# A change to a kernel

A Trainium2 kernel in raw Bass. Each change is traced through the code before it is run; then its result is given, and at the end why.

## The inputs

From the reference program:

~~~python
D_MODEL = 1024
BATCH = 1
SEQ = 2048
DEPTH = 2
DEC_BATCH = 8
DEC_SEQ = 8
PAST_LEN = 16384
PAGE_SIZE = 128
N_PAIRS = DEPTH // 2
GLA_HEADS = 4
GLA_DK = D_MODEL // 16
GLA_DV = D_MODEL // 8
GLA_RANK = 16
GLA_TAU = 16.0
RET_HEADS = 4
RET_DK = D_MODEL // 16
RET_DV = D_MODEL // 8
AB_CHUNK = 64
ROPE_BASE = 10000.0
GDN_HEADS = 8
GDN_DK = D_MODEL // 8
GDN_DV = D_MODEL // 8
CONV_W = 4
CONV_CH = GDN_HEADS * (2 * GDN_DK + GDN_DV)
GDN_CHUNK = 64
EPS = 1e-6
kernel_name = "hybrid_gla_retnet_gdn_adaln_step"
F32 = jnp.float32
_drawn_inputs = setup_inputs
def setup_inputs(seed: int = 0) -> dict:
    key = jax.random.key(seed)
    ks = jax.random.split(key, 24)
    nrm = jax.random.normal
    n_ab = 2 * GLA_HEADS * GLA_DK + 2 * GLA_HEADS * GLA_DV + GLA_RANK + 2 * RET_HEADS * RET_DK + 2 * RET_HEADS * RET_DV
    w_ab = GLA_HEADS * GLA_DV + RET_HEADS * RET_DV
    n_c = CONV_CH + GDN_HEADS * GDN_DV + 2 * GDN_HEADS
    w_c = GDN_HEADS * GDN_DV
    dt = jnp.exp(jax.random.uniform(ks[20], (N_PAIRS, GDN_HEADS), minval=np.log(1e-3), maxval=np.log(1e-1)))
    return {
        "x_prompt": nrm(ks[0], (BATCH, SEQ, D_MODEL), F32),
        "x_sample": nrm(ks[1], (DEC_BATCH, DEC_SEQ, D_MODEL), F32),
        "state_gla": 0.1 * nrm(ks[2], (N_PAIRS, DEC_BATCH, GLA_HEADS, GLA_DK, GLA_DV), F32),
        "state_ret": 0.1 * nrm(ks[3], (N_PAIRS, DEC_BATCH, RET_HEADS, RET_DK, RET_DV), F32),
        "state_delta": 0.1 * nrm(ks[4], (N_PAIRS, DEC_BATCH, GDN_HEADS, GDN_DK, GDN_DV), F32),
        "state_conv": nrm(ks[5], (N_PAIRS, DEC_BATCH, CONV_W - 1, CONV_CH), F32),
        "c_prompt": nrm(ks[6], (BATCH, D_MODEL), F32),
        "c_sample": nrm(ks[7], (DEC_BATCH, D_MODEL), F32),
        "w_ada": nrm(ks[8], (DEPTH, D_MODEL, 3 * D_MODEL), F32) * D_MODEL ** -0.5,
        "b_ada": 0.02 * nrm(ks[9], (DEPTH, 3 * D_MODEL), F32),
        "g_pre": 1.0 + 0.02 * nrm(ks[10], (DEPTH, D_MODEL), F32),
        "g_post": 1.0 + 0.02 * nrm(ks[11], (DEPTH, D_MODEL), F32),
        "w_in_ab": nrm(ks[12], (N_PAIRS, D_MODEL, n_ab), F32) * D_MODEL ** -0.5,
        "w_gla_gate_up": nrm(ks[13], (N_PAIRS, GLA_RANK, GLA_HEADS * GLA_DK), F32) * GLA_RANK ** -0.5,
        "b_gla_gate": 0.1 * nrm(ks[14], (N_PAIRS, GLA_HEADS * GLA_DK), F32),
        "g_norm_gla": 1.0 + 0.02 * nrm(ks[15], (N_PAIRS, GLA_DV), F32),
        "g_norm_ret": 1.0 + 0.02 * nrm(ks[16], (N_PAIRS, RET_DV), F32),
        "w_out_ab": nrm(ks[17], (N_PAIRS, w_ab, D_MODEL), F32) * w_ab ** -0.5,
        "w_in_c": nrm(ks[18], (N_PAIRS, D_MODEL, n_c), F32) * D_MODEL ** -0.5,
        "conv_c": nrm(ks[19], (N_PAIRS, CONV_W, CONV_CH), F32) * CONV_W ** -0.5,
        "a_log_c": jnp.log(jax.random.uniform(ks[21], (N_PAIRS, GDN_HEADS), minval=1.0, maxval=16.0)),
        "dt_bias_c": dt + jnp.log(-jnp.expm1(-dt)),
        "g_norm_c": 1.0 + 0.02 * nrm(ks[22], (N_PAIRS, GDN_DV), F32),
        "w_out_c": nrm(ks[23], (N_PAIRS, w_c, D_MODEL), F32) * w_c ** -0.5,
    }
def setup_inputs(seed=0):
    import zlib
    import numpy as np
    out = dict(_drawn_inputs(seed))
    spreads = {}
    factors = {'g_post': 3.959, 'g_norm_gla': 5.89, 'g_norm_ret': 5.768, 'g_norm_c': 7.105}
    for name, (base, spread) in spreads.items():
        noise = np.random.default_rng([zlib.crc32(name.encode()), seed]).standard_normal(out[name].shape)
        drawn = base * np.exp(spread * noise) if base else spread * noise
        out[name] = __import__('jax').numpy.asarray(drawn.astype(out[name].dtype))
    for name, factor in factors.items():
        out[name] = (out[name] * factor).astype(out[name].dtype)
    return out
~~~

## The kernel

This version passes the check below. Parts that the changes do not touch are left out, as marked.

~~~python
from contextlib import ExitStack
import numpy as np
import concourse.bass as bass
from concourse import mybir
F32 = mybir.dt.float32
BF16, F16 = mybir.dt.bfloat16, mybir.dt.float16
ALU = mybir.AluOpType
ACT = mybir.ActivationFunctionType
P = 128
D = 1024
KT = D // P
BLK = 512
TPB = BLK // P
NSEQ, LSEQ = 8, 8
NS = NSEQ * LSEQ
PAST = 16384
EPS = 1e-6
H = 8
DV = 128
DKA = 64
PAIRS = H // 2
TAU = 16.0
N_AB, N_C = 3088, 4112
CONV = 4
# ... lines 25 to 28 left out
def tables(seq):
# ... lines 30 to 35 left out
    same = (r // LSEQ == c // LSEQ) & (r < NS) & (c < NS)
# ... lines 37 to 52 left out
    head = np.stack([2 * g + i // DKA for g in range(2)], 1)
# ... lines 54 to 79 left out
class Phase:
# ... lines 81 to 83 left out
    def sb(self, name, shape, dt=F32):
        return self.stack.enter_context(self.nc.sbuf_tensor(f"{self.name}_{name}", shape, dt))
    def banks(self, names):
        return [self.stack.enter_context(self.nc.psum_tensor(f"{self.name}_{n}", [P, 512], F32)) for n in names]
# ... lines 88 to 97 left out
class Steps:
# ... lines 99 to 102 left out
    def link(self, ins, tick=None):
        ins.then_inc(self.sem, 1)
        self.k += 1
        self.eng.wait_ge(self.sem, self.base + self.k)
        if tick:
            self.eng.sem_inc(tick, 1)
    def close(self, per_turn):
        assert self.k == per_turn, (self.k, per_turn)
def wait(eng, sem, value):
    if not (isinstance(value, int) and value <= 0):
        eng.wait_ge(sem, value)
def wait_apart(eng, sem, value, tick):
    wait(eng, sem, value)
    eng.sem_inc(tick, 1)
def load_tables(eng, sem, dst, names, table_d):
    at = 0
    for n in names:
        c0, w = TABLE[n]
        eng.dma_start(dst[:, at:at + w], table_d[:, c0:c0 + w]).then_inc(sem, 16)
        at += w
def table_views(dst, names):
    at, out = 0, {}
# ... lines 125 to 134 left out
class Cond:
    RING, CH = 3, 6
# ... lines 137 to 139 left out
        self.ident, self.sel, self.sel_s = ident, sel, sel_s
# ... lines 141 to 143 left out
        self.small_in, self.mm, self.chain, self.mod_ready = s("c_small_in"), s("c_mm"), s("c_chain"), s("c_mod_ready")
# ... lines 145 to 149 left out
        src = self.io["w_ada"][self.layer].rearrange("(k p) n -> p k n", p=P)[:, :, n * 512:(n + 1) * 512]
# ... lines 151 to 158 left out
        before = [j for j in range(n) if self.psM[j] is self.psM[n]]
# ... lines 160 to 165 left out
    def add(self, dve, n):
        part, cols = self.mod[:, n * 512:(n + 1) * 512], slice((n % 2) * 512, (n % 2 + 1) * 512)
# ... lines 168 to 174 left out
        if n < 4:
            dve.scalar_tensor_tensor(part, part, 1.0, self.gpre[:, cols], ALU.add, ALU.mult).then_inc(self.mod_ready, 1)
        else:
            dve.tensor_tensor(part, part, self.gpost[:, cols], ALU.mult).then_inc(self.mod_ready, 1)
# ... lines 179 to 195 left out
    def gates(self, act):
        for j in range(4):
            act.wait_ge(self.spread, j + 1)
            dst, rows = (self.gp, P) if j < 2 else (self.gs, NS)
            act.activation(dst[:, (j % 2) * 512:(j % 2 + 1) * 512], self.psG[j][0:rows, :], ACT.Copy).then_inc(self.gate_ready, 1)
# ... lines 201 to 205 left out
class Prep:
    def __init__(self, nc, ph, layer, x_prompt, x_sample, modT, ident, nt, pst):
        self.nc, self.layer, self.xp, self.xs, self.modT, self.ident, self.nt = nc, layer, x_prompt, x_sample, modT, ident, nt
# ... lines 209 to 220 left out
        self.sq, self.msd, self.rsd, self.xnd, self.tr = s("square"), s("mean_square"), s("rstd"), s("normed"), s("x_turned")
# ... lines 222 to 225 left out
        src = self.xp[bass.ts(t, P), :] if n == P else self.xs
        sp.dma_start(self.x[par][0:n, :], src).then_inc(self.x_in[par], 16)
    def square(self, act, t, par, half, n, junk=None):
        act.wait_ge(self.x_in[par], 16 * (half + 1))
        if junk is None:
            wait(act, self.tr, t)
            junk = self.xn
        act.activation(junk[0:n, :], self.x[par][0:n, :], ACT.Square, accum_out=self.ss[0:n, par:par + 1]).then_inc(self.sq, 1)
    def first_square(self, act, t):
        self.square(act, t, t % 2, t // 2, P, self.room[:, 2 * t:2 * t + 2, :].rearrange("p k n -> p (k n)"))
    def rstd(self, pool, t, par, n):
        wait_apart(pool, self.sq, t + 1, self.tick)
# ... lines 238 to 240 left out
    def norm(self, dve, t, par, n):
        dve.wait_ge(self.rsd, t + 1)
        wait(dve, self.tr, t)
        dve.tensor_scalar(self.xn[0:n, :], self.x[par][0:n, :], self.rs[0:n, par:par + 1], None, ALU.mult).then_inc(self.xnd, 1)
    def turn(self, pe, t, n):
        pe.wait_ge(self.xnd, t + 1)
        wait(pe, self.hf_a, t)
        wait(pe, self.hf_v, t)
# ... lines 249 to 251 left out
    def raw_low(self, act, t):
        act.wait_ge(self.tr, t + 1)
        dst = self.room_next[:, 0:4, t * P:(t + 1) * P]
        act.activation(dst, self.pst[0][:].rearrange("p (k n) -> p k n", n=P), ACT.Copy).then_inc(self.hf_a, 1)
    def raw_high(self, dve, t):
        dve.wait_ge(self.tr, t + 1)
        dst = self.room_next[:, 4:8, t * P:(t + 1) * P]
        dve.tensor_copy(dst, self.pst[1][:].rearrange("p (k n) -> p k n", n=P)).then_inc(self.hf_v, 1)
    def first_low(self, act, modT_ready, m_a, m_v, hi):
# ... lines 261 to 267 left out
        def upper(k):
            act.wait_ge(m_v if k % 2 else m_a, k // 2 + 1)
            act.activation(self.h[0][:, k, :], raw[:, k, :], ACT.Copy).then_inc(hi, 1)
# ... lines 271 to 276 left out
        act.sem_inc(self.hi_done, TPB)
    def first_high(self, dve, modT_ready, m_v, hi, lo_p, lo_v):
# ... lines 279 to 293 left out
        dve.sem_inc(self.lo_done, TPB)
        dve.sem_inc(self.h_ready, 1)
# ... lines 296 to 299 left out
    def modulate_low(self, act, t):
        act.wait_ge(self.tr, t + 1)
        wait(act, self.lo_done, t)
# ... lines 303 to 307 left out
    def modulate_high(self, dve, t):
        dve.wait_ge(self.tr, t + 1)
        wait(dve, self.lo_done, t)
# ... lines 311 to 315 left out
    def modulate_sample(self, dve, chain, t):
        dve.wait_ge(self.tr, t + 1)
        wait(dve, self.lo_done, t)
        m = self.modT
        for k in range(KT):
            src = self.pst[k // 4][:, (k % 4) * P:(k % 4) * P + NS].rearrange("p (s l) -> p s l", l=LSEQ)
            dst = self.hf[:, k, 0:NS].rearrange("p (s l) -> p s l", l=LSEQ)
            last = dve.tensor_tensor(dst, src, bc(m[:, self.layer, 8 + k, 1:9].unsqueeze(2), [P, NSEQ, LSEQ]), ALU.mult)
        chain.link(last)
        for k in range(KT):
            dst = self.hf[:, k, 0:NS].rearrange("p (s l) -> p s l", l=LSEQ)
            last = dve.tensor_tensor(dst, dst, bc(m[:, self.layer, k, 1:9].unsqueeze(2), [P, NSEQ, LSEQ]), ALU.add)
        last.then_inc(self.hf_v, 1)
    def split_hi(self, act, t, low, col, n, copied):
        act.wait_ge(self.hf_a, low)
        act.wait_ge(self.hf_v, t + 1)
        wait(act, self.h_ready, copied)
        act.activation(self.hN[0][:, :, col:col + n], self.hf[:, :, 0:n], ACT.Copy).then_inc(self.hi_done, 1)
# ... lines 334 to 337 left out
    def copy(self, dve, tiles_done, pe_sem, pe_value, n):
        dve.wait_ge(self.lo_done, tiles_done)
        wait(dve, pe_sem, pe_value)
# ... lines 341 to 343 left out
class Weights:
    def __init__(self, nc, ph, src, units, slots, stage=None, place=None):
        self.src, self.units, self.slots = src.rearrange("(k p) n -> p k n", p=P), units, slots
# ... lines 347 to 352 left out
    def load(self, eng, u):
        if u < len(self.units):
            c0, m = self.units[u]
            wait(eng, self.lo_done, u - self.slots + 1)
            eng.dma_start(self.stage[u % self.slots][:, :, 0:m], self.src[:, :, c0:c0 + m]).then_inc(self.stage_in[u % self.slots], 16)
    def hi(self, act, u):
        self.load(act, u + self.slots - 1)
        if u < len(self.units):
            c0, m = self.units[u]
            act.wait_ge(self.stage_in[u % self.slots], 16 * (u // self.slots + 1))
            act.activation(self.place(0, c0, m), self.stage[u % self.slots][:, :, 0:m], ACT.Copy).then_inc(self.hi_done, 1)
# ... lines 364 to 379 left out
def phase_in_ab(nc, io, modT, seq):
    ph = Phase(nc, "inab")
    nb, nt = seq // BLK, seq // P
# ... lines 383 to 399 left out
    RING = 4
    bank = ph.banks([f"b{i}" for i in range(RING)])
# ... lines 402 to 447 left out
    def _(sp):
# ... lines 449 to 469 left out
        sp.sem_inc(u_free, 1)
        sp.sem_inc(r_free, 1)
        for n in range(4):
            sp.sem_inc(vz_out[n], 16)
        def outputs(b, n, tiles, next_loads):
# ... lines 475 to 490 left out
            sp.sem_inc(u_free, 1)
# ... lines 492 to 496 left out
            sp.sem_inc(r_free, 1)
            next_x(2)
            for j in range(4 * tiles):
# ... lines 500 to 502 left out
                dst = io["v0" if i < 2 else "z0"]
# ... lines 504 to 547 left out
    def _(act):
# ... lines 549 to 551 left out
        act.activation(cT[:], bank[3][:, 0:KT * C9].rearrange("p (k c) -> p k c", c=C9), ACT.Copy).then_inc(cT_ready, 1)
# ... lines 553 to 569 left out
        act.sem_inc(evac, RING)
        chain = Steps(act, act_chain)
        def groups(b, n, next_square, first=False):
# ... lines 573 to 575 left out
            for g in range(15 + 4 * ((n + P - 1) // P)):
                src = bank[g % RING]
                ready(g)
                if g == 0:
                    wait(act, centred, b)
                    wait(act, decays, b)
                    act.activation(glr[:, 0:n], src[0:16, 0:n], ACT.Copy).then_inc(evac, 1)
                elif g < 5:
                    if g == 1:
                        act.wait_ge(u_free, b + 1)
                    act.activation(u[:, g - 1, 0:n], src[:, 0:n], ACT.Copy).then_inc(evac, 1)
                elif g < 7:
                    act.activation(y[:, g - 5, 0:n], src[:, 0:n], ACT.Identity, bias=bgu[:, g - 5:g - 4]).then_inc(evac, 1)
                elif g < 11:
                    if g == 7:
                        act.wait_ge(r_free, b + 1)
                    act.activation(r[:, g - 7, 0:n], src[:, 0:n], ACT.Copy).then_inc(evac, 1)
                elif g < 15:
                    act.wait_ge(u_done, b + 1)
                    act.activation(rs[:, g - 11, 0:n], src[:, 0:n], ACT.Copy).then_inc(evac, 1)
                else:
# ... lines 597 to 599 left out
                    act.activation(vz[0:rows, j % 4, :], src[0:rows, :], ACT.Copy if i < 2 else ACT.Silu).then_inc(evac, 1)
# ... lines 601 to 605 left out
                if g == 9:
                    act.wait_ge(centred, b + 1)
                    wait(act, r_done, b)
# ... lines 609 to 649 left out
        chain = Steps(dve, dve_chain)
# ... lines 651 to 710 left out
    def _(pe):
        pe.wait_ge(first_in, 16 * len(first_names))
        pe.wait_ge(silu, 1)
        for k in range(KT):
            last = nc.tensor.transpose(bank[3][:, k * C9:(k + 1) * C9], c_silu[:, k * P:(k + 1) * P], tv["ident"][0:C9, 0:C9])
# ... lines 716 to 731 left out
        def groups(b, n, next_tiles):
            pe.wait_ge(prep.h_ready, b + 1)
            rows = min(n, P)
            for g in range(15 + 4 * ((n + P - 1) // P)):
                dst = bank[g % RING]
                before = g if g >= RING else RING - G + max(j for j in range(G) if j % RING == g)
                pe.wait_ge(evac, b * G + before + 1)
                if g < 5 or 7 <= g < 11:
# ... lines 740 to 742 left out
                    last = product(nc, dst[0:m, 0:n], lambda e, k: w_chan[e][:, k, at:at + m], lambda e, k: prep.h[e][:, k, 0:n])
                elif g < 7:
                    if g == 5:
                        pe.wait_ge(evac, RING + b * G + 1)
                    last = nc.tensor.matmul(dst[:, 0:n], wgu[:, (g - 5) * P:(g - 4) * P], glr[:, 0:n], start=True, stop=True)
                elif g < 15:
                    if g == 11:
                        pe.wait_ge(evac, RING + b * G + 11)
                    last = nc.tensor.matmul(dst[:, 0:n], tv["swap"], r[:, g - 11, 0:n], start=True, stop=True)
                else:
                    i, tc = divmod(g - 15, (n + P - 1) // P)
                    need(9 + 4 * i + 3)
                    last = product(nc, dst[0:rows, :], lambda e, k: prep.h[e][:, k, tc * P:tc * P + rows],
                                   lambda e, k: w_tok[e][:, i, k, :])
                last.then_inc(mm, 1)
                for tc, (t, r_) in enumerate(next_tiles):
# ... lines 759 to 765 left out
class Finish:
    def __init__(self, nc, ph, banks, w_src, stage, dst_p, dst_s):
# ... lines 768 to 780 left out
        self.yp, self.sq, self.ms1, self.ms2, self.rsd = s("projected"), s("y_square"), s("y_sum"), s("y_mean"), s("y_rstd")
# ... lines 782 to 784 left out
        src = src_p[bass.ts(t, P), :] if n == P else src_s
        sp.dma_start(self.x[par][0:n, :], src).then_inc(self.x_in[par], 16)
    def store(self, sp, t, par, n):
        sp.wait_ge(self.done, t + 1)
        dst = self.dst_p[bass.ts(t, P), :] if n == P else self.dst_s
        sp.dma_start(dst, self.x[par][0:n, :]).then_inc(self.out[par], 16)
    def project(self, pe, t, n, half, heads=range(H)):
        if 0 in heads:
            wait(pe, self.gated, t)
        for h in heads:
            for i, (a, b) in enumerate(PASSES):
# ... lines 796 to 800 left out
    def square(self, act, t, n, half):
        act.wait_ge(self.yp, 2 * t + half + 1)
        wait(act, self.ms1, t)
        act.activation(self.junk[0:n, half, :], self.banks[half][0:n, :], ACT.Square, accum_out=self.ss[0:n, half:half + 1]).then_inc(self.sq, 1)
    def rstd(self, pool, t, n):
        pool.wait_ge(self.sq, 2 * t + 2)
# ... lines 807 to 810 left out
        wait(pool, self.gated, t)
        pool.tensor_tensor(self.rs[0:n, :], self.ms[0:n, 1:2], self.mhalf[0:n, 0:1], ALU.pow).then_inc(self.rsd, 1)
    def gated_add(self, dve, t, par, half, n):
        dve.wait_ge(self.rsd, t + 1)
        wait(dve, self.done, t)
        dve.wait_ge(self.x_in[par], 16 * (half + 1))
        for i in range(2):
            c = slice(i * 512, (i + 1) * 512)
# ... lines 819 to 822 left out
def phase_mix_ab(nc, io, seq):
    ph = Phase(nc, "mixab")
    nt = seq // P
    names = ["ident", "incl", "incl_s", "seq", "sel", "sel_s"]
# ... lines 827 to 829 left out
    qk = [ph.sb(f"qk{i}", [P, 8, P]) for i in range(2)]
    v = [ph.sb(f"v{i}", [P, H, DV]) for i in range(2)]
    z = [ph.sb(f"z{i}", [P, H, DV]) for i in range(2)]
    dec = [ph.sb(f"dec{i}", [P, 8]) for i in range(2)]
    ktok = ph.sb("ktok", [P, PAIRS, P])
    sc = [ph.sb(f"sc{i}", [P, PAIRS, P]) for i in range(2)]
    S = ph.sb("S", [P, PAIRS, DV])
    S1 = ph.sb("S1", [P, PAIRS, DV])
    U = ph.sb("U", [P, PAIRS, DV])
    st = ph.sb("st", [P, H, 6])
    mv = ph.sb("mv", [P, H, 2])
    msq = ph.sb("msq", [P, H])
    mse = ph.sb("mse", [P, H])
# ... lines 843 to 853 stand in the diff
    dve_chain = s("dve_chain")
    sm_in, sm_out = s("sm_in"), s("sm_out")
# ... lines 856 to 863 stand in the diff
    mod = ph.sb("mod", [C9, 3 * D])
# ... lines 865 to 871 stand in the diff
    def state_rows(name, pair, sample):
        kind, h0 = (("gla", 2 * pair) if pair < 2 else ("ret", 2 * pair - 4))
        a = io[f"{name}_{kind}" if name == "state" else f"{kind}_{name}"]
        if sample:
            a = a if name == "state" else a[0]
            return a[:, h0:h0 + 2].rearrange("s h k v -> (h k) s v")
        return a[0, 0, h0:h0 + 2].rearrange("h k v -> (h k) v")
    def load_tile(sp, t, par, n):
        tok = bass.ts(t, P) if n == P else slice(seq, seq + NS)
        sp.dma_start(qk[par][:, :, 0:n], io["qk0"][:, :, tok].rearrange("g p n -> p g n")).then_inc(tile_in[par], 16)
        sp.dma_start(v[par][0:n], io["v0"][tok, :].rearrange("n (h d) -> n h d", h=H)).then_inc(tile_in[par], 16)
        sp.dma_start(z[par][0:n], io["z0"][tok, :].rearrange("n (h d) -> n h d", h=H)).then_inc(tile_in[par], 16)
        if n == P:
            sp.dma_start(dec[par][:], io["dec0"][:, bass.ds(t, 1), :].rearrange("p o c -> p (o c)")).then_inc(tile_in[par], 16)
        else:
            sp.dma_start(dec_s[:], io["dec0_s"]).then_inc(tile_in[par], 16)
    @block.sync
    def _(sp):
# ... lines 890 to 899 left out
        def turn(t, par, half, n, n2):
            if n2:
                sp.wait_ge(kv_done, t + 1)
                sp.wait_ge(on_ready, t + 1)
                sp.wait_ge(state_ready, t + 1)
# ... lines 905 to 912 left out
        for p in range(PAIRS):
            sp.dma_start(Ss[p][:], state_rows("state", p, True)).then_inc(sm_in, 16)
# ... lines 915 to 922 left out
        sp.wait_ge(state_ready, nt)
        for p in range(PAIRS):
            sp.dma_start(state_rows("prompt", p, False), S[:, p, :]).then_inc(sm_out, 16)
        sp.dma_start(fin.gate[0:NS, :], io["gate_s"][0]).then_inc(gate_in, 16)
        for p in range(PAIRS):
            sp.wait_ge(state_ready, nt + p + 1)
            sp.dma_start(state_rows("sample", p, True), Ss[p][:]).then_inc(sm_out, 16)
            if p == PAIRS - 2:
# ... lines 931 to 933 left out
        sp.wait_ge(fin.out[1], 16 * (nt // 2))
        sp.wait_ge(sm_out, 32 * PAIRS)
        sp.wait_ge(cond.out, 32)
    @block.gpsimd
    def _(pool):
# ... lines 939 to 944 stand in the diff
            wait_apart(pool, var_ready, t + 1, fin.tick)
            pool.tensor_scalar(mse[0:n, :], msq[0:n, :], EPS, None, ALU.add).then_inc(mean_eps, 1)
            pool.wait_ge(mean_eps, t + 1)
            wait(pool, on_ready, t)
            pool.tensor_tensor(rs[0:n, :], mse[0:n, :], fin.mhalf[0:n, :], ALU.pow).then_inc(rs_ready, 1)
# ... lines 950 to 963 left out
    def _(act):
        act.wait_ge(tile_in[0], 64)
        for unit in range(fin.weights.slots - 1):
            fin.weights.load(act, unit)
        def ktok_copy(t, n):
            act.wait_ge(turned, t + 1)
            wait(act, kv_done, t)
            act.activation(ktok[0:n], kv0[0:n, :].rearrange("p (g c) -> p g c", g=PAIRS), ACT.Copy).then_inc(ktok_ready, 1)
        def oT_copy(t, n):
            act.wait_ge(o_turned, t + 1)
            wait(act, fin.yp, 2 * t)
            for i in range(2):
                last = act.activation(fin.oT_hi[:, 4 * i:4 * i + 4, 0:n], turned_o(i, n), ACT.Copy, scale=gn[:, i:i + 1])
# ... lines 977 to 998 left out
            tile(t)
        fin.square(act, nt - 2, P, 1)
        oT_copy(nt - 1, P)
        cond.load(act, 3)
        fin.square(act, nt - 1, P, 0)
# ... lines 1004 to 1014 stand in the diff
        cond.gates(act)
        fin.square(act, nt, NS, 0)
        fin.square(act, nt, NS, 1)
    @block.vector
    def _(dve):
        dve.wait_ge(tab_in, 16 * len(names))
        dve.wait_ge(init, 1)
        chain = Steps(dve, dve_chain)
        def mask(t):
            dve.wait_ge(scored, t + 1)
            wait(dve, o_done, t)
            for e in range(2):
                b4 = sbank[e][:].rearrange("p (g c) -> p g c", g=PAIRS)
                for r0 in (0, DKA):
                    rows = slice(r0, r0 + DKA)
                    last = dve.tensor_tensor(sc[e][rows, :, r0:P], b4[rows, :, r0:P],
                                             bc(tv["incl"][rows, r0:P].unsqueeze(1), [DKA, PAIRS, P - r0]), ALU.mult)
            last.then_inc(masked, 1)
        def decay_in(t, par, half):
            dve.wait_ge(tile_in[par], 64 * (half + 1))
            wait(dve, state_ready, t)
            wait(dve, o_done, t)
            dve.tensor_tensor(S1[:], S[:], bc(dec[par][:, 0:4].unsqueeze(2), [P, PAIRS, DV]), ALU.mult).then_inc(s1_ready, 1)
        def head(src, h):
            return src[h % 2][:].rearrange("p (g c) -> p g c", g=PAIRS)[:, h // 2, :]
        def stats(t, n, src):
            for h in range(H):
                last = dve.bn_stats(st[0:n, h, :], src(h))
            chain.link(last, tick=fin.tick)
            for h in range(H):
                last = dve.bn_aggr(mv[0:n, h, :], st[0:n, h, :])
            chain.link(last)
            wait(dve, mean_eps, t)
            chain.link(dve.tensor_tensor(msq[0:n, 0:4], mv[0:n, 0:4, 0], mv[0:n, 0:4, 0], ALU.mult))
            dve.tensor_tensor(msq[0:n, 0:4], msq[0:n, 0:4], mv[0:n, 0:4, 1], ALU.add)
            dve.tensor_copy(msq[0:n, 4:8], mv[0:n, 4:8, 1]).then_inc(var_ready, 1)
        def norm_gate(t, par, n, src):
            dve.wait_ge(rs_ready, t + 1)
            wait(dve, o_turned, t)
            for h in range(4):
                dve.scalar_tensor_tensor(on[0:n, h, :], src(h), rs[0:n, h:h + 1], z[par][0:n, h, :], ALU.mult, ALU.mult)
            for h in range(4, H):
                last = dve.tensor_scalar(on[0:n, h, :], src(h), mv[0:n, h, 0:1], rs[0:n, h:h + 1], ALU.subtract, ALU.mult)
            chain.link(last)
# ... lines 1059 to 1070 stand in the diff
            for i in range(2):
                last = dve.scalar_tensor_tensor(fin.oT_lo[:, 4 * i:4 * i + 4, 0:n], turned_o(i, n), gn[:, i:i + 1],
                                                fin.oT_hi[:, 4 * i:4 * i + 4, 0:n], ALU.mult, ALU.subtract)
            last.then_inc(oT_ready, 1)
        def tile(t, par, half):
            early = t if isinstance(t, int) else 2
# ... lines 1077 to 1083 left out
            dve.wait_ge(o_done, t + 1)
            src = lambda h: head(obank, h)
# ... lines 1086 to 1097 left out
        fin.gated_add(dve, nt - 2, 0, nt // 2 - 1, P)
        oT_rest(nt - 1, P)
        dve.wait_ge(cond.small_in, 48)
        cond.add(dve, 0)
        fin.gated_add(dve, nt - 1, 1, nt // 2 - 1, P)
        def by_sequence(p):
# ... lines 1104 to 1109 stand in the diff
            b4 = sbank[e][0:NS, 0:PAIRS * NS].rearrange("p (g c) -> p g c", g=PAIRS)
            last = dve.tensor_tensor(sc[e][0:NS, :, 0:NS], b4, bc(tv["incl_s"][0:NS, 0:NS].unsqueeze(1), [NS, PAIRS, NS]), ALU.mult)
# ... lines 1112 to 1137 stand in the diff
                by_sequence(p + 2)
                cond.add(dve, 4 + p)
        dve.wait_ge(gate_in, 32)
        fin.gated_add(dve, nt, 0, nt // 2, NS)
    @block.tensor
    def _(pe):
        pe.wait_ge(tab_in, 16 * len(names))
# ... lines 1145 to 1151 stand in the diff
        def scores(t, par):
            wait_apart(pe, oT_ready, t - 1, fin.tick)
            for p in range(PAIRS):
                for e in range(2):
                    rows = slice(e * DKA, (e + 1) * DKA)
                    for j in (0, DKA):
                        last = nc.tensor.matmul(sbank[e][j:j + DKA, p * P + j:(p + 1) * P], qk[par][rows, 4 + p, j:j + DKA],
                                                qk[par][rows, p, j:P], start=True, stop=True)
            last.then_inc(scored, 1)
        def outputs(t, par):
            pe.wait_ge(masked, t + 1)
            pe.wait_ge(s1_ready, t + 1)
            wait(pe, on_ready, t)
            dst = lambda e, p: obank[e][:, p * P:(p + 1) * P]
            for p in range(PAIRS):
                for e in range(2):
                    nc.tensor.matmul(dst(e, p), sc[e][:, p, :], v[par][:, 2 * p + e, :], start=p == 0, stop=False)
            for p in range(PAIRS):
                for e in range(2):
                    rows = slice(e * DKA, (e + 1) * DKA)
                    last = nc.tensor.matmul(dst(e, p), qk[par][rows, p, :], S1[rows, p, :], start=False, stop=p == PAIRS - 1)
# ... lines 1173 to 1181 stand in the diff
            for h in range(H):
                last = nc.tensor.transpose(sbank[h // 4][:, (h % 4) * P:(h % 4) * P + n], on[0:n, h, :], ident[0:n, 0:n])
            last.then_inc(o_turned, 1)
        def tile(t, par, half):
            early = t if isinstance(t, int) else 2
# ... lines 1187 to 1208 left out
        pe.wait_ge(state_ready, nt)
# ... lines 1210 to 1212 left out
        fin.project(pe, nt - 1, P, 1)
        q, half = qk[0], nt // 2
        turn_k(nt, 0, half, NS)
        for p in range(PAIRS):
            for e in range(2):
# ... lines 1218 to 1239 stand in the diff
        pe.wait_ge(ktok_ready, nt + 1)
        turn_o(nt, NS)
        cond.chunk(pe, 3)
        pe.wait_ge(oT_ready, nt + 1)
# ... lines 1244 to 1252 stand in the diff
            if p == 2:
                cond.turn(pe)
                cond.spread_gates(pe)
        pe.wait_ge(cond.gate_ready, 4)
        fin.project(pe, nt, NS, 0)
        fin.project(pe, nt, NS, 1)
    ph.end()
def phase_in_c(nc, io, modT, seq):
    ph = Phase(nc, "inc")
    nb, nt = seq // BLK, seq // P
    names = ["ident", "incl", "incl_s"]
# ... lines 1264 to 1273 left out
    rows = so_room[:].rearrange("p i n -> p (i n)")
# ... lines 1275 to 1277 left out
    halo_s = ph.sb("halo_s", [P, NCH, NSEQ, CONV - 1])
# ... lines 1279 to 1283 left out
    RING = 4
    bank = ph.banks([f"b{i}" for i in range(RING)])
# ... lines 1286 to 1296 left out
    prep = Prep(nc, ph, 1, io["x1"], io["x1_s"], modT, tv["ident"], nt, pst)
# ... lines 1298 to 1310 left out
    def _(sp):
# ... lines 1312 to 1321 left out
        for i in range(2):
            sp.sem_inc(so_out[i], 16)
            sp.sem_inc(z_out[i], 16)
# ... lines 1325 to 1343 left out
        for i in range(3):
            sp.dma_start(rows_s[32 * i:32 * i + 3 * NSEQ, :],
# ... lines 1346 to 1351 left out
        sp.dma_start(io["conv_sample"][0].rearrange("s j c -> (s j) c"), tail_s[0:3 * NSEQ, :]).then_inc(tail_out, 16)
# ... lines 1353 to 1389 left out
    def _(act):
# ... lines 1391 to 1393 left out
        for i in range(3):
            last = act.activation(taps[:, 8 * i:8 * i + 8, :], thirds[i][:, 0:8 * CONV].rearrange("p (c i) -> p c i", i=CONV), ACT.Copy)
# ... lines 1396 to 1405 left out
        act.sem_inc(evac, RING)
        act.sem_inc(silu_done, 2)
        def groups(b, n, next_square, first=False):
# ... lines 1409 to 1412 left out
            for g in range(NCH + 3 * ((n + P - 1) // P)):
                src = bank[g % RING]
                act.wait_ge(mm, b * G + g + 1)
                if g < NCH:
                    act.wait_ge(conv_done, NCH * b + g + 1)
                    if n == BLK:
                        act.activation(ub[g % 2][:, CONV - 1:], src[:], ACT.Copy).then_inc(evac, 1)
                    else:
                        u3 = ub[g % 2][:, 0:NSEQ * 11].rearrange("p (s j) -> p s j", j=11)
                        act.activation(u3[:, :, CONV - 1:], src[:, 0:n].rearrange("p (s j) -> p s j", j=LSEQ), ACT.Copy).then_inc(evac, 1)
                else:
# ... lines 1424 to 1428 left out
                    else:
                        act.activation(ab[0:r, bass.ds(b * TPB + tc, 1), :].rearrange("p o c -> p (o c)"), src[0:r, 0:16], ACT.Copy).then_inc(evac, 1)
# ... lines 1431 to 1452 left out
        chain = Steps(act, act_chain)
# ... lines 1454 to 1457 left out
        chain.link(act.activation(tmp[1], tmp[1], ACT.Exp, scale=-1.0))
        chain.link(act.activation(tmp[1], tmp[1], ACT.Ln, bias=1.0))
        chain.close(4)
        act.sem_inc(b_exp, 1)
        for k in range(2):
            act.wait_ge(tail_turned, k + 1)
            for i in range(6):
                src = (bank + pst)[i]
                dst = (tail_p if k == 0 else tail_s)[0:(3 if k == 0 else 3 * NSEQ), i * 512:(i + 1) * 512]
                act.activation(dst, src[0:(3 if k == 0 else 3 * NSEQ), :], ACT.Copy).then_inc(tail_ready, 1)
# ... lines 1468 to 1470 left out
    def _(dve):
# ... lines 1472 to 1479 left out
        dve.sem_inc(conv_done, 2)
        chain = Steps(dve, dve_chain)
        LINKS = 5 * NCH
        def work(b, n, next_tiles):
            chain.turn(LINKS * b if n == BLK else LINKS * b + 1)
            for c in range(NCH):
                dve.wait_ge(evac, RING + b * G + c + 1)
                u_, a_ = ub[c % 2], acc[c % 2]
                if n == BLK:
                    win = lambda i: u_[:, i:i + BLK]
                    a_v, head, tail, h_ = a_[:], u_[:, 0:CONV - 1], u_[:, BLK:], halo[:, c, :]
                else:
# ... lines 1492 to 1494 left out
                    head, tail, h_ = u3[:, :, 0:CONV - 1], u3[:, :, LSEQ:], halo_s[:, c]
# ... lines 1496 to 1541 left out
    def _(pe):
        pe.wait_ge(tab_in, 16 * len(names))
        ident = tv["ident"]
# ... lines 1545 to 1558 left out
        def groups(b, n, next_tiles):
            pe.wait_ge(prep.h_ready, b + 1)
            for g in range(NCH + 3 * ((n + P - 1) // P)):
                dst = bank[g % RING]
# ... lines 1563 to 1608 left out
def phase_mix_c(nc, io, seq):
    ph = Phase(nc, "mixc")
    nt = seq // P
# ... lines 1612 to 1614 left out
    ident = tv["ident"]
# ... lines 1616 to 1621 left out
    ktok = [ph.sb(f"ktok{i}", [P, H, P]) for i in range(2)]
# ... lines 1623 to 1638 left out
    A0, A1, B0, B1, C0, C1, y0, y1 = ph.banks(["A0", "A1", "B0", "B1", "C0", "C1", "y0", "y1"])
# ... lines 1640 to 1646 left out
    Ss = ph.sb("Ss", [P, H, NSEQ, DV])
    s = ph.sem
    tab_in, gate_in, gn_in, oT_hi, init = s("tab_in"), s("gate_in"), s("gn_in"), s("oT_hi"), s("init")
    tile_in, rows_in, z_in = ([s(f"{n}{i}") for i in range(2)] for n in ("tile_in", "rows_in", "z_in"))
    k_turned, q_turned, v_turned, k_sq, q_sq = s("k_turned"), s("q_turned"), s("v_turned"), s("k_square"), s("q_square")
    ktok_ready, v_ready, k_eps, k_rs, k_rs2, wk_ready, ik_ready = (s(n) for n in (
# ... lines 1653 to 1660 left out
    r_mm, o1_mm, x_ready, o1_ready, v_mm, vn_ready, vd_ready, o2_mm, s_mm, o_ready, state_ready = (s(n) for n in (
        "r_mm", "o1_mm", "x_ready", "o1_ready", "v_mm", "vn_ready", "vd_ready", "o2_mm", "s_mm", "o_ready", "state_ready"))
    o_sq, so_ready, on_ready, o_turned, oT_ready, pool_chain = (s(n) for n in (
# ... lines 1664 to 1679 left out
    def nth(t, g, per=1, k=0):
# ... lines 1681 to 1688 left out
    def _(sp):
        def columns(t, n):
            return bass.ts(t, P) if n == P else slice(seq, seq + NS)
        def load_tile(t, par, n):
            sp.dma_start(qkv[par][:, :, 0:n], io["qkv1"][:, :, columns(t, n)].rearrange("c p n -> p c n")).then_inc(tile_in[par], 16)
            sp.dma_start(col[par][0:n, :], io["col1"][columns(t, n), :]).then_inc(tile_in[par], 16)
# ... lines 1695 to 1701 left out
        sp.wait_ge(tile_in[0], 32)
# ... lines 1703 to 1717 left out
        def next_z(t, par, n):
            sp.wait_ge(on_ready, nth(t - 1, 1))
# ... lines 1720 to 1726 left out
        for h in range(H):
            sp.dma_start(Ss[:, h], io["state_delta"][:, h].rearrange("s k v -> k s v")).then_inc(s_in, 16)
# ... lines 1729 to 1740 left out
        sp.wait_ge(state_ready, nth(nt - 1, 1))
# ... lines 1742 to 1745 left out
        for h in range(H):
            sp.wait_ge(state_ready, 2 * nt + h + 1)
            sp.dma_start(io["delta_sample"][0][:, h].rearrange("s k v -> k s v"), Ss[:, h]).then_inc(s_out, 16)
# ... lines 1749 to 1753 left out
    def _(pool):
# ... lines 1755 to 1757 left out
        pool.memset(S[:], 0.0).then_inc(init, 1)
        pool.wait_ge(fin.half_set, 2)
        pool.wait_ge(tab_in, 16 * len(names))
        chain = Steps(pool, pool_chain)
        def decay_logs(t, par, half, n, neg):
            pool.wait_ge(tile_in[par], 32 * (half + 1))
# ... lines 1764 to 1785 left out
        def decayed_values(t, par):
            for g in GRP:
                pool.wait_ge(vn_ready, nth(t, g))
                pool.tensor_tensor(vd[:, gs(g), :], vn[:, gs(g), :], bc(seg[par][:, gs(g), P - 1:P], [P, 4, DV]), ALU.mult).then_inc(vd_ready, 1)
# ... lines 1790 to 1799 left out
        def out_norms(t, n, base):
            chain.turn(base)
            for g in GRP:
# ... lines 1803 to 1810 left out
                pool.tensor_scalar(so[0:n, c], tq[3][0:n, c], DV ** -0.5, None, ALU.mult).then_inc(so_ready, 1)
# ... lines 1812 to 1816 left out
        def body(t, par, base, next_half, x_half, n2=P):
# ... lines 1818 to 1849 left out
    def _(act):
        act.dma_start(qkv[0][:], io["qkv1"][:, :, 0:P].rearrange("c p n -> p c n")).then_inc(tile_in[0], 16)
        act.dma_start(col[0][:], io["col1"][0:P, :]).then_inc(tile_in[0], 16)
        def weights_hi(units):
            for u in units:
                act.wait_ge(fin.weights.stage_in[u], 16)
                act.activation(fin.weights.w[0][:, :, u * P:(u + 1) * P], fin.weights.stage[u][:], ACT.Copy).then_inc(fin.weights.hi_done, 1)
        def last_decay(t, par, half, n):
            act.wait_ge(rows_in[par], 16 * (half + 1))
            if not isinstance(t, int) or t >= 2:
                act.wait_ge(state_ready, nth(t - 2, 1))
# ... lines 1861 to 1873 left out
        def key_copy(t, par, n, g):
            act.activation(ktok[par][0:n, gs(g), :], B[g][0:n], ACT.Copy).then_inc(ktok_ready, 1)
        def query_squares(t, n):
            wait(act, rq_eps, t)
# ... lines 1878 to 1888 left out
        def evacuate(t, k, g, halves, widths):
# ... lines 1890 to 1892 left out
            if not final or w == LEVELS[-1]:
                act.activation(blocks(T[HALF[0], gs(g), :], w, 0), blocks(LT[g][0][HALF[0]], w, 0), ACT.Copy).then_inc(t_lo, 1)
# ... lines 1895 to 1907 left out
        def across(t):
            act.wait_ge(y64_mm, t + 1)
            act.activation(Y64[HALF[1]], L64Y[HALF[1]], ACT.Copy, scale=-1.0).then_inc(y64_ready, 1)
# ... lines 1911 to 1929 left out
        def oT_copy(t, n):
            for g in GRP:
                act.wait_ge(o_turned, nth(t, g))
                act.activation(fin.oT_hi[:, gs(g), 0:n], yv[g][:, :, 0:n], ACT.Copy, scale=gn[:, 0:1]).then_inc(oT_hi, 1)
        def body(t, par, next_half, n2=P):
# ... lines 1935 to 1977 left out
        act.wait_ge(on_ready, nth(nt - 1, 1))
        for g in GRP:
            act.wait_ge(rt_mm, g + 1)
            act.activation(rt(g), A[g], ACT.Copy).then_inc(rt_ready, 1)
# ... lines 1982 to 1990 left out
    def _(dve):
        dve.wait_ge(tab_in, 16 * len(names))
        dve.wait_ge(init, 1)
# ... lines 1994 to 2071 left out
        def state(t, par):
            for g in GRP:
# ... lines 2074 to 2076 left out
                last.then_inc(state_ready, 1)
        def gate(t, par, half, n):
            dve.wait_ge(z_in[par], 16 * (half + 1))
            for g in GRP:
# ... lines 2081 to 2083 left out
                last.then_inc(on_ready, 1)
# ... lines 2085 to 2089 left out
        def gated(t, n, i):
            if i == 0:
                dve.wait_ge(fin.rsd, t + 1)
                wait(dve, fin.done, t)
# ... lines 2094 to 2097 left out
        def body(t, par, z_half, n2=P):
# ... lines 2099 to 2127 left out
        chain = Steps(dve, dve_chain)
# ... lines 2129 to 2144 left out
        dve.sem_inc(ekl_ready, 1)
        dve.wait_ge(s_in, 16 * H)
        def by_sequence(h):
            if h >= 2:
                dve.wait_ge(s_mm, 2 * nt + h - 1)
            dve.tensor_tensor(vdm[h % 2], bc(vd[0:NS, h:h + 1, :], [NS, NSEQ, DV]), bc(tv["seq"][0:NS, :].unsqueeze(2), [NS, NSEQ, DV]),
                              ALU.mult).then_inc(vdm_ready, 1)
# ... lines 2152 to 2155 left out
        for h in range(H):
# ... lines 2157 to 2163 left out
            last.then_inc(state_ready, 1)
# ... lines 2165 to 2171 left out
    def _(pe):
# ... lines 2173 to 2176 left out
        def turn_k(t, par, half, n, g):
            pe.wait_ge(tile_in[par], 32 * (half + 1))
# ... lines 2179 to 2184 left out
        def grams(t, par, n):
            for g in GRP:
                pe.wait_ge(ktok_ready, nth(t, g))
# ... lines 2188 to 2190 left out
        def turn_v(t, par, n):
            for g in GRP:
                wait(pe, o1_ready, nth(t - 1, g) if not isinstance(t, int) or t else 0)
# ... lines 2194 to 2208 left out
        def turn_o(t, n):
            wait(pe, fin.gated, t)
            for g in GRP:
                pe.wait_ge(on_ready, nth(t, g))
# ... lines 2213 to 2250 left out
        def levels(t, halves, widths, beside):
            if t:
                pe.wait_ge(o_ready, nth(t - 1, 1))
                pe.wait_ge(state_ready, nth(t - 1, 1))
# ... lines 2255 to 2311 left out
        def body(t):
# ... lines 2313 to 2329 left out
            if t >= 1:
                wait(pe, fin.weights.lo_done, UNITS)
# ... lines 2332 to 2344 left out
        pe.wait_ge(init, 1)
# ... lines 2346 to 2357 left out
        for g in GRP:
            for i, h in heads(g):
                dst = A[g][:, i, :].rearrange("p (e n) -> p e n", e=2)
# ... lines 2361 to 2383 left out
        for h in range(H):
            pe.wait_ge(vdm_ready, h + 1)
            if h >= 2:
                pe.wait_ge(state_ready, 2 * nt + h - 1)
# ... lines 2388 to 2393 left out
        for part in range(4):
# ... lines 2395 to 2437 left out
~~~

## The check

Each version is built for the chip and then run in the instruction-level simulator with its race detector on. The run must end, and the outputs must be finite and agree with the reference within bounds. A version can fail by a data race, a semaphore race, a deadlock, NaN or inf, wrong values, a read of memory that it has not written, or a refusal by the build. The simulator fills memory that was never written with NaN and refuses most reads of bytes that still belong to an earlier tile.

## Change 1, to the kernel above

~~~diff
--- before.py
+++ after.py
@@ -843,11 +843,11 @@
     rs = ph.sb("rs", [P, H])
     on = ph.sb("on", [P, H, DV])
     b_even, b_odd, o_even, o_odd, kv0, kv1, y0, y1 = ph.banks(["be", "bo", "oe", "oo", "kv0", "kv1", "y0", "y1"])
-    sbank, obank, kvbank = (b_even, b_odd), (o_even, o_odd), (kv0, kv1)
+    sbank, obank = (b_even, b_odd), (o_even, o_odd)
     s = ph.sem
     tab_in, gate_in, gn_in, oT_hi = s("tab_in"), s("gate_in"), s("gn_in"), s("oT_hi")
     tile_in = [s("tile_in0"), s("tile_in1")]
-    init, start = s("init"), s("start")
+    init = s("init")
     turned, ktok_ready, scored, masked, s1_ready, o_done = s("k_turned"), s("ktok_ready"), s("scored"), s("masked"), s("s1_ready"), s("o_done")
     kv_done, state_ready = s("kv_done"), s("state_ready")
     var_ready, mean_eps, rs_ready, on_ready, o_turned, oT_ready = s("var_ready"), s("mean_eps"), s("rs_ready"), s("on_ready"), s("o_turned"), s("oT_ready")
@@ -856,8 +856,10 @@
     Ss = [ph.sb(f"Ss{i}", [P, NSEQ, DV]) for i in range(PAIRS)]
     fin = Finish(nc, ph, (y0, y1), io["w_out_ab"], Ss, io["x1"], io["x1_s"])
     dec_s = ph.sb("dec_s", [P, PAIRS, NSEQ])
-    vm = [ph.sb(f"vm{i}", [NS, NSEQ, 2 * DV]) for i in range(2)]
-    oi = ph.sb("oi", [P, H, NS])
+    vm_room = [ph.sb(f"vm{i}", [P, PAIRS * 9 * NS]) for i in range(2)]
+    vm = [a[0:NS, 0:NSEQ * 2 * DV].rearrange("n (s d) -> n s d", s=NSEQ) for a in vm_room]
+    qm = vm_room[1][:].rearrange("p (g c) -> p g c", g=PAIRS)
+    qm_diag = vm_room[1][:].rearrange("p (g s c) -> p g s c", g=PAIRS, s=NSEQ)[:, :, :, 0:LSEQ]
     cT = ph.sb("cT", [P, KT, C9])
     cT_in, vm_ready = s("cT_in"), s("vm_ready")
     ring = [ph.sb(f"cw{i}", [P, KT, 512]) for i in range(Cond.RING)]
@@ -865,7 +867,7 @@
     gpre, gpost = ph.sb("gpre", [C9, D]), ph.sb("gpost", [C9, D])
     cond = Cond(nc, ph, 1, io, io["modT"], [a[:] for a in ring], mod[:], gpre[:], gpost[:], qk[1][:].rearrange("p g n -> p (g n)"),
                 z[1][0:NS].rearrange("p h d -> p (h d)"), cT, tv["ident"], tv["sel"], tv["sel_s"],
-                (kv1, o_odd, y0, y1, y0, y1), o_even, (o_odd, y0, y1, o_even))
+                (kv1, kv1, y0, y1, y0, y1), o_even, (o_odd, y0, y1, o_even))
     block = ph.block()
     def turned_o(i, n):
         return sbank[i][:].rearrange("p (g c) -> p g c", g=4)[:, :, 0:n]
@@ -939,6 +941,7 @@
         pool.memset(fin.mhalf[:], -0.5).then_inc(fin.half_set, 1)
         pool.memset(sc[0][:], 0.0)
         pool.memset(sc[1][:], 0.0)
+        pool.memset(vm_room[1][:], 0.0)
         pool.memset(S[:], 0.0).then_inc(init, 1)
         pool.wait_ge(fin.half_set, 1)
         def rstd(t, n):
@@ -1004,11 +1007,6 @@
         fin.square(act, nt - 1, P, 1)
         ktok_copy(nt, NS)
         cond.load(act, 4)
-        act.wait_ge(o_done, nt + 1)
-        oi4 = oi[:].rearrange("p (g e) n -> p g e n", e=2)
-        for e in range(2):
-            last = act.activation(oi4[:, :, e, :], sbank[e][:, 0:PAIRS * NS].rearrange("p (g n) -> p g n", n=NS), ACT.Copy)
-        last.then_inc(start, 1)
         cond.load(act, 5)
         oT_copy(nt, NS)
         cond.take(act)
@@ -1059,12 +1057,7 @@
             dve.tensor_tensor(on[0:n, 4:H, :], on[0:n, 4:H, :], z[par][0:n, 4:H, :], ALU.mult).then_inc(on_ready, 1)
         def update(t, par):
             dve.wait_ge(kv_done, t + 1)
-            for e in range(2):
-                rows = slice(e * DKA, (e + 1) * DKA)
-                for i in range(2):
-                    kv = kvbank[i][:].rearrange("p (g e d) -> p g e d", g=2, e=2)[rows, :, e, :]
-                    last = dve.tensor_tensor(U[rows, 2 * i:2 * i + 2, :], S1[rows, 2 * i:2 * i + 2, :], kv, ALU.add)
-            chain.link(last)
+            chain.link(dve.tensor_tensor(U[:], S1[:], kv1[:].rearrange("p (g d) -> p g d", g=PAIRS), ALU.add))
             dve.tensor_tensor(S[:], U[:], bc(dec[par][:, 4:8].unsqueeze(2), [P, PAIRS, DV]), ALU.mult).then_inc(state_ready, 1)
         def oT_rest(t, n):
             dve.wait_ge(oT_hi, t + 1)
@@ -1104,6 +1097,8 @@
             dve.tensor_tensor(vm[p % 2][:], bc(v[0][0:NS, 2 * p:2 * p + 2, :].rearrange("n h d -> n (h d)").unsqueeze(1), [NS, NSEQ, 2 * DV]),
                               bc(tv["seq"][0:NS, :].unsqueeze(2), [NS, NSEQ, 2 * DV]), ALU.mult).then_inc(vm_ready, 1)
         chain.turn(5 * nt)
+        dve.wait_ge(tile_in[0], 64 * (nt // 2 + 1))
+        dve.tensor_copy(qm_diag, qk[0][:, 0:PAIRS, 0:NS].rearrange("p g (s l) -> p g s l", l=LSEQ))
         dve.wait_ge(scored, nt + 1)
         dve.wait_ge(o_done, nt)
         for e in range(2):
@@ -1112,26 +1107,20 @@
         last.then_inc(masked, 1)
         cond.add(dve, 1)
         by_sequence(0)
-        by_sequence(1)
-        dve.wait_ge(start, 1)
-        chain.link(dve.tensor_tensor(oi[:], oi[:], obank[0][:].rearrange("p (h n) -> p h n", n=NS), ALU.add))
-        dve.sem_inc(s1_ready, 1)
-        dve.wait_ge(o_done, nt + 2)
-        src = lambda h: obank[1 - h // 4][0:NS, (h % 4) * DV:(h % 4 + 1) * DV]
+        dve.wait_ge(o_done, nt + 1)
+        src = lambda h: head(obank, h)[0:NS]
         stats(nt, NS, src)
         norm_gate(nt, 0, NS, src)
         cond.add(dve, 2)
         oT_rest(nt, NS)
         cond.add(dve, 3)
+        by_sequence(1)
         dve.wait_ge(sm_in, 16 * PAIRS)
         for p in range(PAIRS):
             dve.wait_ge(kv_done, nt + p + 1)
-            sv = [kv0, kv1, b_even, b_odd]
-            for i in range(4):
-                for e in range(2):
-                    rows = slice(e * DKA, (e + 1) * DKA)
-                    kv = sv[i][:].rearrange("p (s e d) -> p s e d", s=2, e=2)[rows, :, e, :]
-                    last = dve.tensor_tensor(Ss[p][rows, 2 * i:2 * i + 2, :], Ss[p][rows, 2 * i:2 * i + 2, :], kv, ALU.add)
+            for i, kv in enumerate((kv0, kv1)):
+                part = Ss[p][:, 4 * i:4 * i + 4, :]
+                last = dve.tensor_tensor(part, part, kv[:].rearrange("p (s d) -> p s d", s=4), ALU.add)
             chain.link(last)
             dve.tensor_tensor(Ss[p][:], Ss[p][:], bc(dec_s[:, p, :].unsqueeze(2), [P, NSEQ, DV]), ALU.mult).then_inc(state_ready, 1)
             if p < 2:
@@ -1145,7 +1134,7 @@
         ident = tv["ident"]
         def turn_k(t, par, half, n):
             pe.wait_ge(tile_in[par], 64 * (half + 1))
-            wait(pe, state_ready, t)
+            wait(pe, ktok_ready, t)
             for p in range(PAIRS):
                 last = nc.tensor.transpose(kv0[0:n, p * P:(p + 1) * P], qk[par][:, 4 + p, 0:n], ident)
             last.then_inc(turned, 1)
@@ -1173,9 +1162,11 @@
             last.then_inc(o_done, 1)
         def key_values(t, par):
             pe.wait_ge(ktok_ready, t + 1)
+            wait(pe, state_ready, t)
             for p in range(PAIRS):
-                last = nc.tensor.matmul(kvbank[p // 2][:, (p % 2) * 256:(p % 2 + 1) * 256], ktok[:, p, :],
-                                        v[par][:, 2 * p:2 * p + 2, :], start=True, stop=True)
+                for e in range(2):
+                    rows = slice(e * DKA, (e + 1) * DKA)
+                    last = nc.tensor.matmul(kv1[rows, p * DV:(p + 1) * DV], ktok[:, p, rows], v[par][:, 2 * p + e, :], start=True, stop=True)
             last.then_inc(kv_done, 1)
         def turn_o(t, n):
             pe.wait_ge(on_ready, t + 1)
@@ -1218,22 +1209,20 @@
                 rows = slice(e * DKA, (e + 1) * DKA)
                 last = nc.tensor.matmul(sbank[e][0:NS, p * NS:(p + 1) * NS], q[rows, 4 + p, 0:NS], q[rows, p, 0:NS], start=True, stop=True)
         last.then_inc(scored, 1)
-        pe.wait_ge(on_ready, nt)
         cond.chunk(pe, 1)
         pe.wait_ge(masked, nt + 1)
         pe.wait_ge(sm_in, 16 * PAIRS)
+        pe.wait_ge(on_ready, nt)
+        dst = lambda e, p: obank[e][0:NS, p * P:(p + 1) * P]
         for p in range(PAIRS):
             for e in range(2):
-                rows = slice(e * DKA, (e + 1) * DKA)
-                nc.tensor.matmul(obank[0][:, (2 * p + e) * NS:(2 * p + e + 1) * NS], v[0][0:NS, 2 * p + e, :], sc[e][0:NS, p, 0:NS],
-                                 start=True, stop=True)
-                for sq in range(NSEQ):
-                    last = nc.tensor.matmul(sbank[e][:, p * NS + sq * LSEQ:p * NS + (sq + 1) * LSEQ], Ss[p][rows, sq, :],
-                                            q[rows, p, sq * LSEQ:(sq + 1) * LSEQ], start=True, stop=True)
-        last.then_inc(o_done, 1)
-        pe.wait_ge(s1_ready, nt + 1)
-        for h in (4, 5, 6, 7, 0, 1, 2, 3):
-            last = nc.tensor.transpose(obank[1 - h // 4][0:NS, (h % 4) * DV:(h % 4 + 1) * DV], oi[:, h, :], ident)
+                nc.tensor.matmul(dst(e, p), sc[e][0:NS, p, 0:NS], v[0][0:NS, 2 * p + e, :], start=p == 0, stop=False)
+        for sq in range(NSEQ):
+            for p in range(PAIRS):
+                for e in range(2):
+                    rows = slice(e * DKA, (e + 1) * DKA)
+                    last = nc.tensor.matmul(dst(e, p), qm[rows, p, sq * NS:(sq + 1) * NS], Ss[p][rows, sq, :],
+                                            start=False, stop=sq == NSEQ - 1 and p == PAIRS - 1)
         last.then_inc(o_done, 1)
         pe.wait_ge(fin.gated, nt)
         cond.chunk(pe, 2)
@@ -1244,9 +1233,10 @@
         for p in range(PAIRS):
             pe.wait_ge(vm_ready, p + 1)
             pe.wait_ge(state_ready, nt + p)
-            sv = [kv0, kv1, b_even, b_odd]
-            for i in range(4):
-                last = nc.tensor.matmul(sv[i][:], ktok[0:NS, p, :], vm[p % 2][:, 2 * i:2 * i + 2, :], start=True, stop=True)
+            for i, kv in enumerate((kv0, kv1)):
+                for e in range(2):
+                    rows = slice(e * DKA, (e + 1) * DKA)
+                    last = nc.tensor.matmul(kv[rows, :], ktok[0:NS, p, rows], vm[p % 2][:, 4 * i:4 * i + 4, e * DV:(e + 1) * DV], start=True, stop=True)
             last.then_inc(kv_done, 1)
             if p < 2:
                 cond.chunk(pe, 4 + p)
~~~

### Trace

1. Hunks, in order, all in `phase_mix_ab` (nt = 16, NS = 64, PAIRS = 4).
- H1: drops `kvbank` and semaphore `start`.
- H2: `vm` becomes a view of `vm_room[i]` [128, 2304]; `qm` and `qm_diag` alias `vm_room[1]`; `oi` is removed.
- H3: Cond's second `psM` bank changes from `o_odd` to `kv1`.
- H4: pool zeroes `vm_room[1]`.
- H5: ScalarE loses the `oi4` copies, the wait on `o_done` and the `start` increment.
- H6: `update` reads `kv1` only.
- H7: new DVE copy into `qm_diag`, behind `tile_in[0]`.
- H8: `by_sequence(1)` moves later; the `oi` add, its link and `s1_ready` go; `o_done` wait is nt+1; state add reads `kv0`, `kv1`.
- H9: `turn_k` waits on `ktok_ready`, not `state_ready`.
- H10: `key_values` writes `kv1` in row halves behind `state_ready`.
- H11: sample outputs accumulate in `obank` from `sc`, `v`, `qm`, `Ss`.
- H12: sample key-value matmuls go to `kv0`, `kv1`.

2. Layout of `qm`. Each g holds 576 columns. `qm_diag` splits them into 8 blocks of 72 and takes the first 8, so sequence s lands at columns 72s to 72s+7. PE reads `qm[rows, p, sq * NS:(sq + 1) * NS]`. For sq=0 the window 0..63 holds block 0 at local 0..7, and block 1 starts at 72, outside. For sq=3 the window 192..255 holds 216..223, local 24..31. For sq=7 the window 448..511 holds 504..511, local 56..63; block 6 ends at 439. Local offset is 8·sq, the tokens of sequence sq. All other columns hold the memset's zeros. SBUF grows by 2×1024 bytes and loses 2048 with `oi`.

3. Is the memset ordered before the copy? `pool.memset(vm_room[1][:], 0.0)` stands before `pool.memset(S[:], 0.0).then_inc(init, 1)`, both over all 128 partitions, so each core handles its own 16 partitions in FIFO order, and `init` needs all eight cores. DVE opens with `dve.wait_ge(init, 1)`, which precedes the copy.

4. The copy into `qm_diag`. It waits `tile_in[0] >= 64 * 9 = 576`; even tiles 0..14 give 8×64 = 512 and the sample load adds 64, the same value `turn_k(nt, 0, half, NS)` uses. The copy carries no increment. Does PE see it finished? The next DVE instructions are the two mask products, ending in `last.then_inc(masked, 1)`, and PE runs `pe.wait_ge(masked, nt + 1)` before any read of `qm`. The Trainium skill's page "PSUM — Partial Sum Buffer" states the VectorE queue is strict FIFO and that an attached increment fires at completion, so `masked` = 17 covers the earlier copy. The neighbours write `sc`, which is disjoint.

5. Alias `vm[1]` over `qm`. `by_sequence(1)` overwrites rows 0..63, columns 0..2047 of `vm_room[1]`. It now follows `dve.wait_ge(o_done, nt + 1)`, and `o_done` = 17 is attached to the last `qm` matmul; the Trainium skill's page "TensorE: Matmul & The Clock Gate" says matmuls end in program order. `by_sequence(0)` writes `vm_room[0]` only. The `vm_ready` count is unchanged: 1, 2, then 3 and 4 from `by_sequence(p + 2)`, each after `kv_done` nt+p+1.

6. Written-bits in `obank`. The order is p=0 e=0 (start, `o_even`), p=0 e=1 (start, `o_odd`), then p=1..3 without start. Each bank gets one start over partitions 0..63, two quadrants, whole bank; p=1..3 find clear bits in columns 128..511 and overwrite. The 64 `qm` matmuls then add onto set bits. Shapes: `sc` [64,64] with `v` [64,128]; `qm` [64,64] with `Ss[p][rows, sq, :]` [64,128], both starting on partition 0 or 64. Head 2p+e sits in `obank[e]` block p, which is what `head(obank, h)` reads.

7. Row tiles in one bank. The PSUM page warns that different row tiles must not write one bank together. In `obank[1]` the `sc` matmuls use rows 0..63 and the `qm` matmuls rows 64..127. The last `sc` write to `o_odd` (p=3) is followed by one `o_even` matmul and then an `o_odd` write from the other row tile. Both are PE instructions in program order with no semaphore; how the race detector treats that pair is not in the printed lines. This stays an open risk. In H10 and H12 the halves are column tiles on disjoint partitions, which the page allows.

8. Reuse of `obank`. `pe.wait_ge(on_ready, nt)` precedes the writes and follows the last prompt `norm_gate` reads of PSUM, since the increment sits on its final instruction. Cond's uses of `o_even` and `o_odd` come at p == 2, after `oT_ready` nt+1.

9. `kv0` in the prompt loop. Writer `turn_k(t)`, reader `ktok_copy(t-1)`. `wait(pe, ktok_ready, t)` needs t copies: t=0 none, t=8 eight, t=16 sixteen. `kv0` no longer holds key-values, so the removed `state_ready` wait has nothing to guard there.

10. `kv1` in the prompt loop. `key_values(t)` waits `state_ready >= t`, which `update(t-1)` raises after its linked read of `kv1`. Values: `ktok[:, p, rows]` gives 64 output partitions at `rows`, columns p·128, matching `S[rows, p, :]` for head 2p+e. Each start clears only its own quadrants' bits and nothing accumulates. One link per `update` remains, so `chain.turn(5 * nt)` holds; the sample section loses one link, and no `close` is printed for it.

11. Cond chunks 0 and 1 both in `kv1`. Chunk 0 follows `pe.wait_ge(state_ready, nt)` by position; its call and the bodies of `chunk` and `add` are left out. The printed `before = [j for j in range(n) if self.psM[j] is self.psM[n]]` gives [0] for n=1, the chunk whose bank is reused. `cond.add(dve, 0)` precedes the sample mask on DVE, so a wait by chunk 1 on it closes no cycle. `cond.add(dve, 1)` reads `kv1` before `norm_gate(nt)` and `oT_rest(nt)`; H12's writes stand behind `pe.wait_ge(oT_ready, nt + 1)`.

12. H12. `kv0` holds sequences 0..3, `kv1` 4..7; the moving operand is [64, 4, 128], 512 columns, one bank. p=0 follows `ktok_ready` nt+1 and `oT_ready` nt+1. For p=1 and p=3, `state_ready >= nt + p` follows DVE's linked reads of both banks. DVE's in-place write of `Ss[p]` waits `kv_done` nt+p+1, later on PE than the `Ss` reads of H11.

13. Waits removed with H5 and H8. ScalarE goes from `ktok_copy(nt)` to `cond.load(act, 5)`, whose own wait is left out; the dropped `o_done` wait implied chunk 1 done. `oT_copy` keeps `o_turned`. `turn_o(nt)` writes `sbank` after `on_ready` nt+1, later than the mask's reads. No printed wait on `s1_ready` nt+1 or `o_done` nt+2 remains.

14. Weighing. No printed line gives a certain fault. The riskiest new access is `by_sequence(1)` overwriting `qm`, closed by `dve.wait_ge(o_done, nt + 1)`; next is PE's read of `qm`, closed by `pe.wait_ge(masked, nt + 1)`. Possible faults, in order: a race on `kv1` or the weight ring in unprinted Cond lines, then the row-tile pair of step 7. The forecast is a pass.

Verdict before the run: it passes the check (chance of passing: 77 in 100).

### Result

The version failed with a data race.

~~~text
PsumBankConflict: PSUM bank conflict (core 0): PE WRITE(mixab_oo) and the earlier PE WRITE(mixab_oo) both use PSUM bank 3, partitions 0-31, and nothing orders them: the earlier instruction is PE instruction #4590 and engine PE is only synchronized with PE instructions through #4574. PSUM collision: two Tensor Engine matmuls from different row tiles (stationary operands at SBUF partitions 0 and 64, tiling mode 64x64) write the same PSUM bank quadrant (partitions 0-63 and 0-63) without ordering. The PE array runs different row tiles of one tiling mode concurrently; on trn2 this is NRT error 1004 (PSUM_COLLISION) at 4 or more fp32 columns per matmul and silently wrong sums at 1-2 columns.
Prior Instruction I-6231 :  PE Matmult out=[dt.float32@mixab_oo_set+384:[[512, 64], [1, 128]]] in=[dt.float32@mixab_v0_set+896:[[1024, 64], [1, 128]], dt.float32@mixab_sc1_set+384:[[512, 64], [1, 64]]] start_tensor_calc=False stop_tensor_calc=False tile_size=(64, 64) tile_position=(0, 0) 
Current Instruction I-6233 :  PE Matmult out=[dt.float32@mixab_oo_set:[[512, 64], [1, 128]]] in=[dt.float32@mixab_Ss0_set+65536:[[1024, 64], [1, 128]], dt.float32@mixab_vm1_set+147456:[[2304, 64], [1, 64]]] start_tensor_calc=False stop_tensor_calc=False tile_size=(64, 64) tile_position=(64, 0) 
~~~

## Trying a fix

Step 7 found it: I-6231, the `sc1` product for p=3 at row tile 0, and I-6233, the first `vm1`/`Ss0` product at row tile 64, both write `mixab_oo`. #4590 lies past synchronized #4574. PE must wait for the last `sc` product's completion before the `qm` loop.

~~~diff
--- before.py
+++ after.py
@@ -848,5 +848,5 @@
     tab_in, gate_in, gn_in, oT_hi = s("tab_in"), s("gate_in"), s("gn_in"), s("oT_hi")
     tile_in = [s("tile_in0"), s("tile_in1")]
-    init = s("init")
+    init, start = s("init"), s("start")
     turned, ktok_ready, scored, masked, s1_ready, o_done = s("k_turned"), s("ktok_ready"), s("scored"), s("masked"), s("s1_ready"), s("o_done")
     kv_done, state_ready = s("kv_done"), s("state_ready")
@@ -1217,5 +1217,7 @@
         for p in range(PAIRS):
             for e in range(2):
-                nc.tensor.matmul(dst(e, p), sc[e][0:NS, p, 0:NS], v[0][0:NS, 2 * p + e, :], start=p == 0, stop=False)
+                last = nc.tensor.matmul(dst(e, p), sc[e][0:NS, p, 0:NS], v[0][0:NS, 2 * p + e, :], start=p == 0, stop=False)
+        last.then_inc(start, 1)
+        pe.wait_ge(start, 1)
         for sq in range(NSEQ):
             for p in range(PAIRS):
~~~

The final `sc` product, p=3 and e=1, raises `start`; matmuls complete in order, so the wait covers every earlier row-tile-0 write of `mixab_oo` before row tile 64 begins. PE supplies the increment itself, so no cycle arises, and `o_done` still ends at nt+1 = 17. The semaphore existed before the change. What remains is a race the first report hid, in the left-out `Cond` lines or over `kv1`; that seems less likely than a pass. Chance of passing: 84 in 100.

The patched version passed the check.

The pass confirms that ordering the `sc` products before the `qm` products closes the reported conflict, and it showed no race in the left-out `Cond` lines or on `kv1`. The patched version was not run on a chip. The patch cures the fault and keeps the accumulation in `obank`. It gives up the overlap at that one point, also for the `o_even` products, which share row tile 0 and had no need of the wait. No other printed place needs the same mend.

## Why change 1 failed

The rule that decides the case is in the Trainium skill's page "PSUM — Partial Sum Buffer": different row tiles may not access one PSUM bank at the same time, and software must synchronise them. Disjoint columns do not help, since the unit is bank × quadrant.

Before the change the sample code kept one row tile per bank for these products: the `sc` products went to `obank[0]` and the state products to `sbank[e]`. On a chip the page's measurement gives error 1004 at 4 or more columns; these matmuls write 128 (not run).

The trace in hindsight. Step 7 found the exact pair and then left it open with "how the race detector treats that pair is not in the printed lines". That left room for program order on PE to be enough. The page it cited settles the point: software must synchronise row tiles. The message adds that the array runs different row tiles of one tiling mode concurrently. The printed slices `sc[e][0:NS, p, 0:NS]` and `qm[rows, p, ...]` with e=1 start on partitions 0 and 64, with no wait between the loops. Step 14 was therefore wrong in "No printed line gives a certain fault", and in ranking this pair below a race in unprinted Cond lines. The patched version leaves Cond alone and passes, so the check saw no such race.

To carry over. When matmuls of fewer than 128 rows write one PSUM bank, whether or not they accumulate, list the start partition of each stationary operand per bank. Where the row tile changes within one tiling mode over the same quadrants, look for a PE wait, direct or through another engine, that holds the later matmul until the earlier one has completed. Program order on PE is not such a wait; without one, or an explicit drain between the two, expect a conflict.
